# LayerNorm statistics of the conformer block computed from shifted values during the depthwise convolution

A Trainium2 kernel in raw Bass, reviewed for correctness before it was run.

## The reference

~~~python
import math
import jax, jax.numpy as jnp
from jax import lax
import numpy as np
D_MODEL = 1024
BATCH = 1
SEQ = 512
DEPTH = 2
N_A_LAYERS = DEPTH // 2
N_B_LAYERS = DEPTH - N_A_LAYERS
CONV_WIDTH = 31
D_FF = 2816
FFN_CONV_WIDTH = 3
N_HEADS = 8
HEAD_DIM = 64
V_DIM = 2 * HEAD_DIM
Q_BLOCK = 128
EPS = 1e-6
NEG_INF = -1e30
kernel_name = "yoco_conformer_diffattn_convffn"
def lambda_init_fn(layer_idx):
    return 0.8 - 0.6 * math.exp(-0.3 * layer_idx)
def rms_norm(x, g):
    xf = x.astype(jnp.float32)
    y = xf * lax.rsqrt(jnp.mean(xf * xf, axis=-1, keepdims=True) + EPS)
    return (y * g.astype(jnp.float32)).astype(x.dtype)
def layer_norm(x, g, b):
    xf = x.astype(jnp.float32)
    mu = jnp.mean(xf, axis=-1, keepdims=True)
    xc = xf - mu
    y = xc * lax.rsqrt(jnp.mean(xc * xc, axis=-1, keepdims=True) + EPS)
    return (y * g.astype(jnp.float32) + b.astype(jnp.float32)).astype(x.dtype)
def causal_depthwise_conv(u, w, b):
    width, c = w.shape
    y = lax.conv_general_dilated(
        u, w.reshape(width, 1, c).astype(u.dtype), window_strides=(1,),
        padding=[(width - 1, 0)], dimension_numbers=('NWC', 'WIO', 'NWC'),
        feature_group_count=c)
    return y + b.astype(u.dtype)
def conformer_conv_module(x, norm_g, pw1_w, pw1_b, dw_w, dw_b, ln_g, ln_b, pw2_w, pw2_b):
    h = rms_norm(x, norm_g)
    u = h @ pw1_w + pw1_b
    u = u[..., :D_MODEL] * jax.nn.sigmoid(u[..., D_MODEL:])
    u = causal_depthwise_conv(u, dw_w, dw_b)
    u = jax.nn.silu(layer_norm(u, ln_g, ln_b))
    return x + u @ pw2_w + pw2_b
def conv_ffn(x, norm_g, w_in, dw_w, dw_b, w_out):
    h = rms_norm(x, norm_g)
    u = causal_depthwise_conv(h @ w_in, dw_w, dw_b)
    gate, up = u[..., :D_FF], u[..., D_FF:]
    return x + (jax.nn.silu(gate) * up) @ w_out
def diff_attention(q, k, v, lam):
    b, s = q.shape[0], q.shape[1]
    nb = s // Q_BLOCK
    scale = HEAD_DIM ** -0.5
    q_blocks = jnp.moveaxis(q.reshape(b, nb, Q_BLOCK, N_HEADS, 2, HEAD_DIM), 1, 0)
    key_pos = jnp.arange(s)
    vf = v.astype(jnp.float32)
    def one_block(args):
        qb, start = args
        scores = jnp.einsum('bqhcd,bkhcd->bhcqk', qb, k,
                            preferred_element_type=jnp.float32) * scale
        q_pos = start + jnp.arange(Q_BLOCK)
        causal = key_pos[None, :] <= q_pos[:, None]
        probs = jax.nn.softmax(jnp.where(causal, scores, NEG_INF), axis=-1)
        diff = probs[:, :, 0] - lam * probs[:, :, 1]
        return jnp.einsum('bhqk,bkhe->bqhe', diff, vf)
    out = lax.map(one_block, (q_blocks, jnp.arange(nb) * Q_BLOCK))
    return jnp.moveaxis(out, 0, 1).reshape(b, s, N_HEADS, V_DIM)
def setup_inputs(seed: int = 0) -> dict:
    key = jax.random.key(seed)
    ks = iter(jax.random.split(key, 40))
    def nrm(shape, scale):
        return jax.random.normal(next(ks), shape, jnp.float32) * scale
    def gain(shape):
        return 1.0 + 0.05 * jax.random.normal(next(ks), shape, jnp.float32)
    na, nbl, d = N_A_LAYERS, N_B_LAYERS, D_MODEL
    qk_width = N_HEADS * 2 * HEAD_DIM
    v_width = N_HEADS * V_DIM
    return {
        "x": nrm((BATCH, SEQ, d), 1.0),
        "conv_norm_g": gain((na, d)),
        "conv_pw1_w": nrm((na, d, 2 * d), d ** -0.5),
        "conv_pw1_b": nrm((na, 2 * d), 0.02),
        "conv_dw_w": nrm((na, CONV_WIDTH, d), CONV_WIDTH ** -0.5),
        "conv_dw_b": nrm((na, d), 0.02),
        "conv_ln_g": gain((na, d)),
        "conv_ln_b": nrm((na, d), 0.02),
        "conv_pw2_w": nrm((na, d, d), d ** -0.5),
        "conv_pw2_b": nrm((na, d), 0.02),
        "kv_norm_g": gain((d,)),
        "w_k": nrm((d, qk_width), d ** -0.5),
        "w_v": nrm((d, v_width), d ** -0.5),
        "k_norm_g": gain((HEAD_DIM,)),
        "attn_norm_g": gain((nbl, d)),
        "w_q": nrm((nbl, d, qk_width), d ** -0.5),
        "q_norm_g": gain((nbl, HEAD_DIM)),
        "lambda_q1": nrm((nbl, HEAD_DIM), 0.1),
        "lambda_k1": nrm((nbl, HEAD_DIM), 0.1),
        "lambda_q2": nrm((nbl, HEAD_DIM), 0.1),
        "lambda_k2": nrm((nbl, HEAD_DIM), 0.1),
        "subln_g": gain((nbl, V_DIM)),
        "w_o": nrm((nbl, v_width, d), v_width ** -0.5),
        "ffn_norm_g": gain((DEPTH, d)),
        "ffn_w_in": nrm((DEPTH, d, 2 * D_FF), d ** -0.5),
        "ffn_dw_w": nrm((DEPTH, FFN_CONV_WIDTH, 2 * D_FF), FFN_CONV_WIDTH ** -0.5),
        "ffn_dw_b": nrm((DEPTH, 2 * D_FF), 0.02),
        "ffn_w_out": nrm((DEPTH, D_FF, d), D_FF ** -0.5),
    }
def reference(x, conv_norm_g, conv_pw1_w, conv_pw1_b, conv_dw_w, conv_dw_b, conv_ln_g, conv_ln_b,
              conv_pw2_w, conv_pw2_b, kv_norm_g, w_k, w_v, k_norm_g, attn_norm_g, w_q, q_norm_g,
              lambda_q1, lambda_k1, lambda_q2, lambda_k2, subln_g, w_o, ffn_norm_g, ffn_w_in,
              ffn_dw_w, ffn_dw_b, ffn_w_out):
    b, s, _ = x.shape
    for layer in range(DEPTH):
        if layer < N_A_LAYERS:
            i = layer
            x = conformer_conv_module(x, conv_norm_g[i], conv_pw1_w[i], conv_pw1_b[i], conv_dw_w[i],
                                      conv_dw_b[i], conv_ln_g[i], conv_ln_b[i], conv_pw2_w[i],
                                      conv_pw2_b[i])
        else:
            j = layer - N_A_LAYERS
            if j == 0:
                hk = rms_norm(x, kv_norm_g)
                k_sh = rms_norm((hk @ w_k).reshape(b, s, N_HEADS, 2, HEAD_DIM), k_norm_g)
                v_sh = (hk @ w_v).reshape(b, s, N_HEADS, V_DIM)
            lam_init = lambda_init_fn(layer)
            lam = (jnp.exp(jnp.sum(lambda_q1[j].astype(jnp.float32) * lambda_k1[j].astype(jnp.float32)))
                   - jnp.exp(jnp.sum(lambda_q2[j].astype(jnp.float32) * lambda_k2[j].astype(jnp.float32)))
                   + lam_init)
            h = rms_norm(x, attn_norm_g[j])
            q = rms_norm((h @ w_q[j]).reshape(b, s, N_HEADS, 2, HEAD_DIM), q_norm_g[j])
            o = diff_attention(q, k_sh, v_sh, lam)
            o = rms_norm(o, subln_g[j]) * (1.0 - lam_init)
            x = x + (o.reshape(b, s, N_HEADS * V_DIM) @ w_o[j].astype(jnp.float32)).astype(x.dtype)
        x = conv_ffn(x, ffn_norm_g[layer], ffn_w_in[layer], ffn_dw_w[layer], ffn_dw_b[layer],
                     ffn_w_out[layer])
    return x
_drawn_inputs = setup_inputs
def setup_inputs(seed=0):
    import zlib
    import numpy as np
    out = dict(_drawn_inputs(seed))
    spreads = {}
    factors = {'conv_ln_b': 2.674,
     'k_norm_g': 3.409,
     'attn_norm_g': 3.393,
     'q_norm_g': 2.799,
     'lambda_k1': 4.885,
     'lambda_q2': 5.458,
     'lambda_k2': 8.0,
     'ffn_dw_b': 2.812}
    for name, (base, spread) in spreads.items():
        noise = np.random.default_rng([zlib.crc32(name.encode()), seed]).standard_normal(out[name].shape)
        drawn = base * np.exp(spread * noise) if base else spread * noise
        out[name] = __import__('jax').numpy.asarray(drawn.astype(out[name].dtype))
    for name, factor in factors.items():
        out[name] = (out[name] * factor).astype(out[name].dtype)
    return out
~~~

## The kernel before

This version passed the check below.

Parts that the change does not touch are left out, as marked.

~~~python
import math
from contextlib import ExitStack, contextmanager
import numpy as np
import concourse.bass as bass
from concourse import mybir
F32 = mybir.dt.float32
F32R = mybir.dt.float32r
BF16 = mybir.dt.bfloat16
ALU = mybir.AluOpType
ACT = mybir.ActivationFunctionType
AX_X = mybir.AxisListType.X
P = 128
D = 1024
SEQ = 512
KT = D // P
TB = SEQ // P
TAPS = 31
D_FF = 2816
FT = D_FF // P
FTAPS = 3
HEADS = 8
HD = 64
VD = 2 * HD
EPS = 1e-6
NEG = -1e30
LAM_INIT = 0.8 - 0.6 * math.exp(-0.3)
RING = 2
SLOT = KT * 2 * P
TILE0 = 2
GROUPS = HEADS // 2
CHUNKS = [KT, KT, FT - 2 * KT]
DVE_TILES = [0, 1, 2, 3]
PE_TILES = [4, 5, 6, 7]
PHASES = 2
FIRST_PARAMS = 3 * KT
WARM = 14
OFFSETS = (TAPS + 1) // PHASES
BAND = (TAPS + 2) * HD
HALF_SEQ = SEQ // PHASES
PHASE_COLS = HALF_SEQ + OFFSETS - 1
BANDS = PHASES * len(PE_TILES)
PARAM_WIDTHS = [
    ("conv_norm_g", KT), ("pw1_b", 2 * KT), ("dw_w", KT * TAPS), ("dw_b", KT), ("ln_g", KT), ("ln_b", KT),
    ("pw2_b", KT), ("kv_norm_g", KT), ("attn_norm_g", KT), ("ffn_norm_g", 2 * KT), ("ffn_dw_w", 2 * 2 * FT * FTAPS),
    ("ffn_dw_b", 2 * 2 * FT), ("k_norm_g", 1), ("q_norm_g", 1), ("subln_g", 1),
]
PARAM_AT = {}
N_PARAMS = 0
for _name, _width in PARAM_WIDTHS:
    PARAM_AT[_name] = N_PARAMS
    N_PARAMS += _width
def unit_plan():
    first, widths = {}, []
    def phase(name, count, width=SLOT):
        first[name] = len(widths)
        widths.extend([width] * count)
    def ffn(layer):
# ... lines 58 to 68 left out
FIRST, WIDTHS, STARTS = unit_plan()
UNITS = len(WIDTHS)
SETS = [[3], [2, 0], [1]]
ORDER = [b for blocks in SETS for b in blocks]
PLACE = {b: ORDER.index(b) for b in ORDER}
SET_OF = {b: n for n, blocks in enumerate(SETS) for b in blocks}
COLUMN = {3: 0, 2: 0, 0: 3 * P, 1: 0}
TRI = {b: b * (b + 1) // 2 * P for b in ORDER}
def component(h, n, c):
    return 8 * h + 2 * PLACE[SETS[n][0]] + (c + 1) * len(SETS[n])
SLOTS = [["turn K"], [], ["turn C"], ["turn Q"], ["output"], ["score A"], ["norm output"], ["score B"],
         [], ["turn A", "turn output"], ["score C"], ["turn B"]]
LATE = ("turn C", "output", "norm output", "turn output")
LEAD = 20
WO_PAIRS = [2, 3, 0, 1]
PART = 5
HELD = 6
FILL = {q: [("part",) + divmod(n, PART) for n in (2 * q, 2 * q + 1)] for q in range(10)}
# ... lines 87 to 90 left out
PART_ADDED = {3: 0, 5: 1, 8: 2, 10: 3}
LETTER = {"A": 0, "B": 1, "C": 2}
# ... lines 93 to 105 left out
class Own:
    def __init__(self, engine, semaphore):
        self.engine, self.semaphore, self.base, self.count = engine, semaphore, 0, 0
    def mark(self, instruction):
        instruction.then_inc(self.semaphore, 1)
        self.count += 1
        return self.count
    def wait(self, count):
        self.engine.wait_ge(self.semaphore, self.base + count)
    @contextmanager
# ... lines 116 to 122 left out
def trunk(nc, x_t, stream, params, lambdas, out_t):
    with ExitStack() as ctx:
        def sb(name, shape, dtype=F32):
            return ctx.enter_context(nc.sbuf_tensor(name, shape, dtype))
        def sem(name):
            return ctx.enter_context(nc.semaphore(name))
        HOME = 2048
# ... lines 130 to 153 left out
        gq8 = small[:, 1:2]
        gsub = small[:, 2:3]
        neg_lam = small[:, 3:4]
        lam_sum = small[:, 4:6]
        lam_exp = small[:, 6:8]
        rs_t = small[:, 8:12]
        rs_t_in = small[:, 12:16]
        neg_max = small[:, 16:24]
        prob_sum = small[:, 24:32]
        inv = small[:, 108:124].rearrange("p (h b c) -> p h b c", h=2, c=2)
        ratio = small[:, 32:36]
        o_ms = small[:, 44:48]
        o_in = small[:, 48:52]
        o_scale = small[:, 52:56]
        half = small[:, 56:57]
        dw_b_sum = small[:, 57:58]
        dw_b_mean = small[:, 58:59]
        stat = small[:, 60:76]
        kq_scale = small[:, 76:92]
        sq, at = put("sq", area, [P, 2, SEQ])
        sq_sum, at = put("sq_sum", at, [P, SEQ])
        rs, at = put("rs", at, [P, SEQ])
        ms, own_area = put("ms", at, [P, SEQ])
        UP = SEQ + FTAPS - 1
        ffn_u, at = put("ffn_u", own_area, [P, 4, UP])
        ffn_t, at = put("ffn_t", at, [P, 4, SEQ])
        CP = SEQ + TAPS - 1
        conv_u, at = put("conv_u", conv_area, [P, KT, CP])
        u2, at = put("u2", at, [P, BANDS, PHASE_COLS])
        assert at <= area
        conv_a, at = put("conv_a", own_area, [P, 2, SEQ])
        conv_b, at = put("conv_b", at, [P, SEQ])
        conv_c, at = put("conv_c", at, [P, KT, SEQ])
        ln_sq, at = put("ln_sq", at, [P, 2, SEQ])
        band_sb, at = put("band_sb", at, [P, 2 * SLOT])
        zeros = band_sb[:, 2 * SLOT - BAND:2 * SLOT]
        neg_mean = conv_a[:, 0, :]
        lam_in, at = put("lam_in", at, [P, 4, HD])
        lam_prod, at = put("lam_prod", at, [P, 2, HD])
        v_hi, at = put("v_hi", area, [P, 2, TB, 2 * VD], F32R)
        v_lo, at = put("v_lo", at, [P, 2, TB, 2 * VD], F32R)
        k_sb, at = put("k_sb", at, [P, 2, TB, 2 * P])
        q_sb, at = put("q_sb", at, [P, 2, TB, 2 * P])
        kq_sq, at = put("kq_sq", at, [P, TB, 2 * P])
        kT_hi, at = put("kT_hi", at, [P, SEQ], F32R)
        kT_lo, at = put("kT_lo", at, [P, SEQ], F32R)
        qT_hi, at = put("qT_hi", at, [P, SEQ], F32R)
        qT_lo, at = put("qT_lo", at, [P, SEQ], F32R)
        dT_hi, at = put("dT_hi", at, [P, 10 * P], F32R)
        dT_lo, at = put("dT_lo", at, [P, 10 * P], F32R)
        prob, at = put("prob", at, [P, 2, 2, SEQ])
        o_sb, at = put("o_sb", at, [P, TB, VD])
        bank = [ctx.enter_context(nc.psum_tensor(f"bank{n}", [P, SEQ], F32)) for n in range(8)]
        CONV = (4, 5, 6)
        BIAS = 3
        VAR = 0
        band = nc.dram_tensor("band", (len(PE_TILES), P, BAND), F32, kind="Internal").ap()
        NORM = 7
        WO_LAST = (4, 5, 6, 2)
        par_in = sem("par_in")
        par_rest = sem("par_rest")
        lam_in_sem = sem("lam_in")
        x_in = [sem(f"x_in{n}") for n in range(KT)]
        w_in = [sem(f"w_in{n}") for n in range(RING)]
        w_first = sem("w_first")
        w_first_hi = sem("w_first_hi")
        w_first_lo = sem("w_first_lo")
        w_hi_done = sem("w_hi_done")
        w_hi_part = sem("w_hi_part")
        w_lo_done = sem("w_lo_done")
        tiles = sem("tiles")
# ... lines 225 to 244 left out
        a_hi_done = sem("a_hi_done")
        a_lo_done = sem("a_lo_done")
        c_g = sem("c_g")
        c_sig = sem("c_sig")
        c_u = sem("c_u")
        pad_done = sem("pad_done")
        c_tap = sem("c_tap")
        c_done = sem("c_done")
        zeros_set = sem("zeros_set")
        band_zero = [sem(f"band_zero{n}") for n in range(2)]
        band_set = sem("band_set")
        band_in = [sem(f"band_in{n}") for n in range(4)]
        band_used = sem("band_used")
        band_out = sem("band_out")
        u_split = sem("u_split")
        bias_summed = sem("bias_summed")
        bias_mm = sem("bias_mm")
        mean_mm = sem("mean_mm")
        xc_done = sem("xc_done")
        xc_sq = sem("xc_sq")
        var_mm = sem("var_mm")
        var_ms = sem("var_ms")
        var_rs = sem("var_rs")
        y_n = sem("y_n")
        y_s = sem("y_s")
        v_half = sem("v_half")
        v_hi_s = sem("v_hi_s")
        kq_squared = sem("kq_squared")
        kq_summed = sem("kq_summed")
        kq_rooted = sem("kq_rooted")
        kq_normed = sem("kq_normed")
        turned = sem("turned")
        turned_hi = sem("turned_hi")
        turned_lo = sem("turned_lo")
        s_done = sem("s_done")
        m_done = sem("m_done")
        e_done = sem("e_done")
        d_done = sem("d_done")
# ... lines 283 to 301 left out
        XG = {"conv": 0, "ffn0": KT, "kqv": 2 * KT, "ffn1": 3 * KT}
        SQ = XG
# ... lines 304 to 311 left out
        def _(sp):
# ... lines 313 to 320 left out
            sp.dma_start(lam_in, lambdas).then_inc(lam_in_sem, 16)
            def fill(tile):
                sp.dma_start(bass.AP(band.tensor, tile * P * BAND, [[BAND, P], [1, BAND]]), zeros).then_inc(band_zero[tile // 2], 16)
            def load_band(n):
                tile, h = divmod(n, 2)
# ... lines 326 to 329 left out
            def scatter(pair):
                sp.wait_ge(band_zero[pair], 32)
                for i in (2 * pair, 2 * pair + 1):
                    for h in range(2):
                        sp.dma_start(bass.AP(band.tensor, (i * P + h * HD) * BAND + HD, [[BAND + 1, HD], [HD, TAPS]]),
                                     bass.AP(params.tensor, h * HD * N_PARAMS + PARAM_AT["dw_w"] + PE_TILES[i] * TAPS,
                                             [[N_PARAMS, HD], [1, TAPS]]),
                                     allow_slow_non_contiguous=True).then_inc(band_set, 16)
            sp.wait_ge(zeros_set, 1)
            for n in range(RING, KT, RING):
# ... lines 340 to 345 left out
                else:
                    scatter((n - 2 * RING) // RING)
            sp.wait_ge(band_set, 32 * len(PE_TILES))
            for n in range(2):
                sp.wait_ge(w_lo_done, KT - RING + n + 1)
# ... lines 351 to 385 left out
        def _(pool):
# ... lines 387 to 413 left out
            def dense(g, q):
# ... lines 415 to 417 left out
                if q in (5, 8):
                    u = q // 8
                    pool.wait_ge(kq_summed, 2 * g + u + 1)
                    own.wait(own.mark(pool.tensor_scalar(kq_scale, stat, 1.0 / HD, EPS, ALU.mult, ALU.add)))
                    own.wait(own.mark(power(kq_scale, kq_scale, [P, 4 * TB])))
                    by_block = kq_scale.rearrange("p (b c) -> p b c", c=4)
                    pool.tensor_tensor(by_block, by_block, rs_t.rearrange("p (b c) -> p b c", c=1).broadcast_to([P, TB, 4]),
                                       ALU.mult).then_inc(kq_rooted, 1)
            def step(h, name):
                if name == "output":
                    pool.wait_ge(o_squared, h + 1)
                    own.wait(own.mark(pool.tensor_scalar(o_in, o_ms, 1.0 / VD, EPS, ALU.mult, ALU.add)))
                    own.wait(own.mark(power(o_in, o_in, [P, TB])))
                    pool.tensor_tensor(o_scale, o_in, inv[:, h % 2, :, 0], ALU.mult).then_inc(o_root, 1)
            attention_schedule(dense, step)
        @block.scalar
        def _(act):
            places = iter(range(92, 108))
            def fetch_table(function):
                at = next(places)
                act.activation(small[:, at:at + 1], eps, function)
# ... lines 439 to 442 left out
            def split_gained(n, parts):
# ... lines 444 to 447 left out
                for k in (2 * part + i for part in parts for i in range(2)):
                    cols = slice(k * 2 * P, (k + 1) * 2 * P)
                    got = act.activation(w_hi[:, j, cols], w_raw[:, j, cols], ACT.Copy, scale=p(row_gain[n], k))
                    if k % 2:
                        got.then_inc(w_hi_part, 1)
            def xg_tile(stage, k, square=True):
                scale = p(gains[stage][0], gains[stage][1] + k) if gains[stage] else 1.0
                act.activation(xg_hi[:, k, :], x[:, k, :], ACT.Copy, scale=scale).then_inc(xg_hi_done, 1)
                if square:
                    act.wait_ge(sq_added, SQ[stage] + k + 1)
                    act.activation(sq[:, k % 2, :], x[:, k, :], ACT.Square).then_inc(sq_done, 1)
            def mean_square(stage_n):
                if stage_n:
                    fetch_table(ACT.Sqrt)
                act.wait_ge(norm_mm, stage_n + 1)
                act.activation(ms, bank[NORM][:, :], ACT.Sqrt, bias=eps, scale=1.0 / D).then_inc(norm_ms, 1)
                fetch_table(ACT.Silu if stage_n else ACT.Sigmoid)
            act.wait_ge(dve_const, 1)
# ... lines 466 to 469 left out
            def first_square(k):
                act.wait_ge(sq_added, SQ["conv"] + k + 1)
                act.activation(sq[:, k % 2, :], x[:, k, :], ACT.Square).then_inc(sq_done, 1)
            squares = {4: (0, 1), 5: (2,), 6: (3,)}
            for k in range(KT):
# ... lines 475 to 487 left out
            for m in range(KT):
                act.wait_ge(c_g, m + 1)
                act.activation(conv_a[:, 1, :], conv_a[:, 1, :], ACT.Sigmoid, bias=p("pw1_b", KT + m)).then_inc(c_sig, 1)
                if 0 < m < KT - 2:
                    split_weights(m + 2, m % RING)
                act.wait_ge(c_u, m + 1)
                if m in PE_TILES:
                    act.wait_ge(pad_done, 1)
                    n = 2 * (m - PE_TILES[0])
                    for h in range(2):
                        for r in range(PHASES):
                            got = act.activation(u2[r * HD:(r + 1) * HD, n + h, :],
                                                 conv_u[h * HD:(h + 1) * HD, m, r:CP:PHASES], ACT.Copy)
                    got.then_inc(u_split, 1)
                else:
                    act.activation(conv_c[:, m, :], conv_u[:, m, 0:SEQ], ACT.Identity, bias=p("dw_b", m),
                                   scale=p("dw_w", m * TAPS)).then_inc(c_tap, 1)
            for n in range(BANDS):
                tile, h = divmod(n, 2)
                act.wait_ge(band_used, n + 1)
                for e in range(PHASES):
                    got = act.activation(conv_c[h * HD:(h + 1) * HD, PE_TILES[tile], e:SEQ:PHASES],
                                         bank[CONV[n % len(CONV)]][(1 - e) * HD:(2 - e) * HD, 0:HALF_SEQ], ACT.Copy)
                got.then_inc(band_out, 1)
                if n in (2, 3):
                    split_weights(KT + n % 2, n % 2)
            fetch_table(ACT.Sqrt)
            for k in range(KT):
                act.wait_ge(xc_done, k + 1)
                if k >= 2:
                    act.wait_ge(var_mm, k - 1)
                act.activation(ln_sq[:, k % 2, :], conv_c[:, k, :], ACT.Square).then_inc(xc_sq, 1)
            act.wait_ge(var_mm, KT)
            act.activation(ms, bank[VAR][:, :], ACT.Sqrt, bias=eps, scale=1.0 / D).then_inc(var_ms, 1)
            fetch_table(ACT.Silu)
            for k in range(KT):
                act.wait_ge(y_n, k + 1)
                act.activation(conv_c[:, k, :], conv_c[:, k, :], ACT.Silu, bias=p("ln_b", k),
                               scale=p("ln_g", k)).then_inc(y_s, 1)
                act.wait_ge(y_s, k + 1)
                act.activation(act_hi[:, k, :], conv_c[:, k, :], ACT.Copy).then_inc(a_hi_done, 1)
            def residual_units(first, count, stage, ahead=1):
                for u in range(count):
                    n = first + u
                    split = n + ahead
                    if split in row_gain:
                        pass
                    elif split < UNITS and n not in (FIRST["pw2"], FIRST["wo"], FIRST["wo"] + 1, FIRST["wo"] + 2):
                        split_weights(split, split % RING)
# ... lines 537 to 545 left out
            def ffn(layer, next_stage):
                for c, count in enumerate(CHUNKS):
# ... lines 548 to 553 left out
                    def unit(i, j):
                        n, f, t = n0 + j + 2 * i, f0 + j + 2 * i, t0 + j + 2 * i
                        for s in range(2):
# ... lines 557 to 559 left out
                            act.activation(ffn_t[:, 2 * j + s, :], ffn_u[:, 2 * j + s, FTAPS - 1:UP], ACT.Identity,
                                           bias=p("ffn_dw_b", at + t),
                                           scale=p("ffn_dw_w", (at + t) * FTAPS + FTAPS - 1)).then_inc(tap0, 1)
                        act.wait_ge(taps_done, 2 * f + 1)
                        act.activation(ffn_t[:, 2 * j, :], ffn_t[:, 2 * j, :], ACT.Silu).then_inc(silu_done, 1)
# ... lines 565 to 575 left out
            def dense(g, q):
# ... lines 577 to 601 left out
                if g == 0 and q == 1:
                    act.wait_ge(norm_mm, 3)
                    act.activation(rs_t_in, bank[NORM][:, 0:TB], ACT.Sqrt, bias=eps, scale=1.0 / D).then_inc(norm_ms, 1)
                if u < 2 and part % 2 == 1:
                    act.wait_ge(tiles, TILE0 + 2 * n + part // 2 + 1)
# ... lines 607 to 658 left out
        def _(dve):
# ... lines 660 to 673 left out
            def xg_lo_tile(stage, k):
                scale = p(gains[stage][0], gains[stage][1] + k) if gains[stage] else 1.0
                dve.wait_ge(xg_hi_done, XG[stage] + k + 1)
                dve.scalar_tensor_tensor(out=xg_lo[:, k, :], in0=x[:, k, :], scalar=scale,
                                         in1=xg_hi[:, k, :].bitcast(F32), op0=ALU.mult, op1=sub).then_inc(xg_lo_done, 1)
            own.mark(dve.memset(ones[:, :], 1.0))
            dve.memset(conv_u[:, :, 0:TAPS - 1], 0.0).then_inc(pad_done, 1)
            n = own.mark(dve.memset(eps, EPS))
            own.wait(n)
            dve.sem_inc(banks_free, RING)
            dve.sem_inc(a_lo_done, 2)
# ... lines 685 to 691 left out
            def add_square(stage, k):
                at = SQ[stage]
                dve.wait_ge(sq_done, at + k + 1)
                if k == 1:
                    dve.tensor_tensor(sq_sum, sq[:, 0, :], sq[:, 1, :], ALU.add).then_inc(sq_added, 2)
                else:
                    dve.wait_ge(sq_added, 2 + at + k)
                    dve.tensor_tensor(sq_sum, sq_sum, sq[:, k % 2, :], ALU.add).then_inc(sq_added, 1)
            for k in range(KT):
                dve.wait_ge(x_in[k], 16)
# ... lines 702 to 709 left out
            def inverse_root(n):
                dve.wait_ge(norm_ms, n)
                dve.reciprocal(rs, ms).then_inc(norm_rs, 1)
                dve.wait_ge(norm_rs, n)
            inverse_root(1)
            taps = [(n, t) for n in range(len(DVE_TILES)) for t in range(1, TAPS + 1)]
            last = [None, None]
            def convolve(count):
                for n, t in taps[:count]:
                    m = DVE_TILES[n]
                    if t == TAPS:
                        own.wait(last[0])
                        own.wait(last[1])
                        last[1] = None
                        dve.tensor_tensor(conv_c[:, m, :], conv_c[:, m, :], conv_b, ALU.add).then_inc(c_done, 1)
                        continue
                    src = conv_u[:, m, t:t + SEQ]
                    w = p("dw_w", m * TAPS + t)
                    which = t % 2
                    if t == 1:
                        dve.wait_ge(c_u, m + 1)
                        if n:
                            dve.wait_ge(c_done, n)
                        last[1] = own.mark(dve.tensor_scalar(conv_b, src, w, None, ALU.mult))
                        continue
                    if t == 2:
                        dve.wait_ge(c_tap, n + 1)
                    else:
                        own.wait(last[which])
                    chain = conv_b if which else conv_c[:, m, :]
                    last[which] = own.mark(dve.scalar_tensor_tensor(out=chain, in0=src, scalar=w, in1=chain,
                                                                    op0=ALU.mult, op1=ALU.add))
                del taps[:count]
            for m in range(KT):
# ... lines 744 to 748 left out
                dve.wait_ge(tiles, TILE0 + 2 * m + 2)
                dve.tensor_tensor(conv_a[:, 1, :], bank[2 * j + 1][:, :], rs, ALU.mult).then_inc(c_g, 1)
                if m == 0:
                    split_weights(2, 0)
                else:
                    convolve(2)
                own.wait(a)
                dve.wait_ge(c_sig, m + 1)
                dve.sem_inc(banks_free, 1)
                if m == 0:
                    dve.wait_ge(par_rest, 16)
                dve.scalar_tensor_tensor(out=conv_u[:, m, TAPS - 1:CP], in0=conv_a[:, 0, :], scalar=p("pw1_b", m),
                                         in1=conv_a[:, 1, :], op0=ALU.add, op1=ALU.mult).then_inc(c_u, 1)
                convolve(4)
                if 0 < m < KT - 2:
                    split_weights(m + 2, j)
            convolve(4)
            dve.tensor_reduce(dw_b_sum, p("dw_b", PE_TILES[0], len(PE_TILES)), AX_X, ALU.add).then_inc(bias_summed, 1)
            dve.wait_ge(lam_in_sem, 16)
            own.wait(own.mark(dve.tensor_tensor(lam_prod, lam_in[:, 0:2], lam_in[:, 2:4], ALU.mult)))
            dve.tensor_reduce(lam_sum, lam_prod, AX_X, ALU.add).then_inc(lam_summed, 1)
            own.mark(dve.tensor_scalar(gq8, p("q_norm_g"), HD ** -0.5, None, ALU.mult))
            own.mark(dve.tensor_scalar(gsub, p("subln_g"), 1.0 - LAM_INIT, None, ALU.mult))
            convolve(16)
            split_weights(KT, 0)
            dve.wait_ge(bias_mm, 1)
            own.mark(dve.tensor_scalar(dw_b_mean, bank[BIAS][:, 0:1], -1.0 / D, None, ALU.mult))
            convolve(12)
            split_weights(KT + 1, 1)
            convolve(len(taps))
            dve.wait_ge(mean_mm, 1)
            dve.wait_ge(c_done, len(DVE_TILES))
            dve.wait_ge(band_out, BANDS)
            own.wait(own.mark(dve.tensor_scalar(neg_mean, bank[NORM][:, :], -1.0 / D, dw_b_mean, ALU.mult, ALU.add)))
            for k in range(KT):
                if k in DVE_TILES:
                    xc = dve.tensor_tensor(conv_c[:, k, :], conv_c[:, k, :], neg_mean, ALU.add)
                else:
                    xc = dve.scalar_tensor_tensor(out=conv_c[:, k, :], in0=conv_c[:, k, :], scalar=p("dw_b", k), in1=neg_mean,
                                                  op0=ALU.add, op1=ALU.add)
                xc.then_inc(xc_done, 1)
            dve.wait_ge(var_ms, 1)
            dve.reciprocal(rs, ms).then_inc(var_rs, 1)
            dve.wait_ge(var_rs, 1)
            dve.wait_ge(xc_done, KT)
            for k in range(KT + 1):
                if k < KT:
                    dve.tensor_tensor(conv_c[:, k, :], conv_c[:, k, :], rs, ALU.mult).then_inc(y_n, 1)
                if k >= 1:
                    dve.wait_ge(a_hi_done, k)
                    dve.tensor_tensor(act_lo[:, k - 1, :], conv_c[:, k - 1, :], act_hi[:, k - 1, :].bitcast(F32),
                                      sub).then_inc(a_lo_done, 1)
            def residual_units(first, stage, bias=None):
                for u in range(KT // 2):
                    n = first + u
                    if n + 1 in row_gain:
                        split_gained(n + 1, range(4))
                    elif n + 1 < UNITS and n not in (FIRST["wo"], FIRST["wo"] + 1, FIRST["wo"] + 2, FIRST["pw2"]):
                        split_weights(n + 1, (n + 1) % RING)
                    for j in range(2):
                        k = 2 * u + j
                        dve.wait_ge(tiles, TILE0 + 2 * n + j + 1)
                        b = bank[2 * (n % RING) + j][:, :]
# ... lines 812 to 826 left out
                    else:
                        own.wait(own.count)
                    dve.sem_inc(banks_free, 1)
            residual_units(FIRST["pw2"], "ffn0", "pw2_b")
            def ffn(layer, next_stage):
                own.wait(own.mark(dve.memset(ffn_u[:, :, 0:FTAPS - 1], 0.0)))
                split_weights(FIRST["in", layer, 0] + 1, 1)
                inverse_root(2 if layer == 0 else 4)
                for c, count in enumerate(CHUNKS):
                    n0 = FIRST["in", layer, c]
                    f0 = layer * FT + sum(CHUNKS[:c])
                    t0 = sum(CHUNKS[:c])
                    def unit(i, j, split=True):
                        n, f, t = n0 + j + 2 * i, f0 + j + 2 * i, t0 + j + 2 * i
                        for s in range(2):
# ... lines 842 to 844 left out
                            w = (layer * 2 * FT + s * FT + t) * FTAPS
                            dve.tensor_tensor(u[:, FTAPS - 1:UP], bank[2 * j + s][:, :], rs, ALU.mult).then_inc(u_done, 1)
                            if s == 0 and split:
                                split_weights(n + 1, 1 - j)
# ... lines 849 to 851 left out
                            dve.wait_ge(tap0, 2 * f + s + 1)
                            own.wait(own.mark(dve.scalar_tensor_tensor(
                                out=v, in0=u[:, 1:1 + SEQ], scalar=p("ffn_dw_w", w + 1), in1=v,
                                op0=ALU.mult, op1=ALU.add)))
                            dve.scalar_tensor_tensor(out=v, in0=u[:, 0:SEQ], scalar=p("ffn_dw_w", w), in1=v,
                                                     op0=ALU.mult, op1=ALU.add).then_inc(taps_done, 1)
                        dve.wait_ge(taps_done, 2 * f + 2)
                        dve.wait_ge(silu_done, f + 1)
                        dve.tensor_tensor(v, v, ffn_t[:, 2 * j, :], ALU.mult).then_inc(prod_done, 1)
                        dve.wait_ge(a_hi_done, KT + f + 1)
                        dve.tensor_tensor(act_lo[:, bass.ds(t - t0, 1), :], v.rearrange("p (a b) -> p a b", a=1),
                                          act_hi[:, bass.ds(t - t0, 1), :].bitcast(F32), sub).then_inc(a_lo_done, 1)
                    first = 0
                    if c == 0:
# ... lines 866 to 873 left out
            def dense(g, q):
                if g == GROUPS:
                    if q == 2:
                        split_weights(FIRST["wo"] + 1, 1)
                    if q in PART_ADDED:
                        tile = PART_ADDED[q]
                        dve.wait_ge(part_done, tile + 1)
                        dve.tensor_tensor(x[:, 4 + tile, :], bank[tile][:, :], x[:, 4 + tile, :], ALU.add).then_inc(part_added, 1)
                    if q in (6, 7, 11, 12):
                        j, half = divmod((6, 7, 11, 12).index(q), 2)
# ... lines 884 to 964 left out
            def step(h, name):
                if name == "turn K":
                    dve.wait_ge(turned_hi, 2 * h + 1)
                    dve.scalar_tensor_tensor(out=kT_lo[:, :], in0=bank[7][:, :], scalar=p("k_norm_g"),
                                             in1=kT_hi[:, :].bitcast(F32), op0=ALU.mult, op1=sub).then_inc(turned_lo, 1)
                elif name == "turn Q":
                    dve.wait_ge(turned_hi, 2 * h + 2)
                    dve.scalar_tensor_tensor(out=qT_lo[:, :], in0=bank[6][:, :], scalar=gq8,
                                             in1=qT_hi[:, :].bitcast(F32), op0=ALU.mult, op1=sub).then_inc(turned_lo, 1)
                elif name == "norm output":
                    dve.wait_ge(o_root, h + 1)
                    dve.tensor_tensor(o_sb[:, :, :], bank[7][:, :].rearrange("p (b d) -> p b d", d=VD),
                                      o_scale.rearrange("p (b d) -> p b d", d=1).broadcast_to([P, TB, VD]),
                                      ALU.mult).then_inc(o_normed, 1)
                elif name == "turn output":
                    dve.wait_ge(oT_h, h + 1)
                    dve.scalar_tensor_tensor(out=act_lo[:, h, :], in0=bank[7][:, :], scalar=gsub,
                                             in1=act_hi[:, h, :].bitcast(F32), op0=ALU.mult, op1=sub).then_inc(oT_l, 1)
                elif name == "score A":
                    maxima(h, 0)
# ... lines 985 to 1002 left out
        def _(pe):
# ... lines 1004 to 1010 left out
            def begin(n):
                pe.wait_ge(w_lo_done, n + 1)
                pe.wait_ge(banks_free, n + 1)
            def unit(n, j, hi, lo, count, late=0, ready=None, between=None, at=None, begun=False, each=None):
                if begun:
                    pe.wait_ge(w_first_lo, 1)
# ... lines 1017 to 1034 left out
            def square_sum(stage_n):
                pe.wait_ge(sq_added, 2 + KT * (stage_n + 1))
                pe.matmul(bank[NORM][:, :], ones[:, :], sq_sum, start=True, stop=True).then_inc(norm_mm, 1)
            def square_add(k):
                pe.wait_ge(sq_done, SQ["ffn1"] + k + 1)
                pe.matmul(bank[NORM][:, :], ones[:, :], sq[:, k % 2, :], start=(k == 0), stop=(k == KT - 1),
                          skip_group_check=True).then_inc(norm_mm if k == KT - 1 else sq_added, 1)
            def xg_ready(stage):
                return lambda k: pe.wait_ge(xg_lo_done, XG[stage] + k + 1)
            pe.wait_ge(dve_const, 1)
            pe.wait_ge(const_ready, 4)
            pe.sem_inc(tiles, TILE0)
            for _ in range(WARM):
                pe.matmul(bank[0][:, 0:P], ident[:, :], ones[:, :], start=True, stop=True)
            def first_ready(k):
                if k == KT // 2:
                    begin(0)
                xg_ready("conv")(k)
            unit(0, 0, xg_hi, xg_lo, KT, 4, first_ready, begun=True)
            unit(1, 1, xg_hi, xg_lo, KT, between=lambda: square_sum(0), at=1)
            with pe.Fori(1, KT // 2) as i:
                for j in range(2):
                    unit(2 * i + j, j, xg_hi, xg_lo, KT)
            def mean(m, start=False, stop=False):
                return pe.matmul(bank[NORM][:, :], ones[:, :], conv_c[:, m, :], start=start, stop=stop, skip_group_check=True)
            for n in range(BANDS):
                tile, h = divmod(n, 2)
                pe.wait_ge(u_split, tile + 1)
                pe.wait_ge(band_in[band_slot(n)], band_count(n))
                if n >= len(CONV):
                    pe.wait_ge(band_out, n - len(CONV) + 1)
                for o in range(OFFSETS):
                    got = pe.matmul(bank[CONV[n % len(CONV)]][:, 0:HALF_SEQ], band_home(n)[:, o * P:(o + 1) * P],
                                    u2[:, n, o:o + HALF_SEQ], start=o == 0, stop=o == OFFSETS - 1, skip_group_check=True)
                got.then_inc(band_used, 1)
                if n == 1:
                    pe.wait_ge(bias_summed, 1)
                    pe.wait_ge(banks_free, RING + KT)
                    pe.matmul(bank[BIAS][:, 0:1], ones[:, :], dw_b_sum, start=True, stop=True,
                              skip_group_check=True).then_inc(bias_mm, 1)
                if h == 1:
                    if tile < len(DVE_TILES) - 1:
                        pe.wait_ge(c_done, tile + 1)
                        mean(DVE_TILES[tile], start=tile == 0)
                    if tile:
                        pe.wait_ge(band_out, 2 * tile)
                        mean(PE_TILES[tile - 1])
            pe.wait_ge(c_done, len(DVE_TILES))
            mean(DVE_TILES[-1])
            pe.wait_ge(band_out, BANDS)
            mean(PE_TILES[-1], stop=True).then_inc(mean_mm, 1)
            for k in range(KT):
                pe.wait_ge(xc_sq, k + 1)
                pe.matmul(bank[VAR][:, :], ones[:, :], ln_sq[:, k % 2, :], start=k == 0, stop=k == KT - 1).then_inc(var_mm, 1)
            def residual_units(first, hi, lo, count, late, ready):
                unit(first, 0, hi, lo, count, late, ready)
                unit(first + 1, 1, hi, lo, count)
                unit(first + 2, 0, hi, lo, count)
                unit(first + 3, 1, hi, lo, count)
            residual_units(FIRST["pw2"], act_hi, act_lo, KT, KT, lambda k: pe.wait_ge(a_lo_done, 2 + k + 1))
            def ffn(layer):
                hi, lo = xg_hi, xg_lo
                for c, count in enumerate(CHUNKS):
                    n0 = FIRST["in", layer, c]
                    i0 = 0
                    if c == 0:
                        if layer == 0:
                            unit(n0, 0, hi, lo, KT, 2, xg_ready("ffn0"), lambda: square_sum(1), KT - 3)
                        else:
# ... lines 1104 to 1112 left out
            def dense(g, q):
                if g == GROUPS:
                    for kind, tile, k in FILL.get(q, []):
# ... lines 1116 to 1122 left out
                        elif kind == "held":
                            if k == 0:
                                pe.wait_ge(part_added, tile + 1)
                                pe.wait_ge(w_lo_done, FIRST["wo"] + RING + tile // 2 + 1)
                            passes(bank[tile][:, :], tile // 2, tile % 2, k, act_hi, act_lo, 0, KT - 1, wo_hi, wo_lo)
                        else:
# ... lines 1129 to 1160 left out
            def scores(h, n):
# ... lines 1162 to 1172 left out
                for c in range(2):
                    for b in SETS[n]:
                        pe.matmul(block(c, b)[:, b * P:(b + 1) * P], ident16[:, :], mask16[:, :], start=False, stop=True,
                                  skip_group_check=True).then_inc(s_done, 1)
            def step(h, name):
                g, r = divmod(h, 2)
# ... lines 1179 to 1259 left out
def kernel(**inputs):
# ... lines 1261 to 1281 left out
    args = [nc.dram_tensor(n, a.shape, F32, kind="ExternalInput").ap() for n, a in arrays.items()]
    out = nc.dram_tensor("out_t", (D, SEQ), F32, kind="ExternalOutput").ap()
# ... lines 1284 to 1287 left out
~~~

## The change

The LayerNorm statistics move into the convolution phase instead of following it. Each position is shifted by the mean of channel tiles 0, 1 and 2. Shifted tiles are squared and summed as they finish, and the true mean and variance come from a small correction. The variance, square root and reciprocal run on a [128, 4] layout, and a ones-times-diagonal matmul broadcasts the reciprocal root to all partitions.

~~~diff
--- before.py
+++ after.py
@@ -38,8 +38,10 @@
 BAND = (TAPS + 2) * HD
 HALF_SEQ = SEQ // PHASES
 PHASE_COLS = HALF_SEQ + OFFSETS - 1
 BANDS = PHASES * len(PE_TILES)
+LN_ORDER = [0, 1, 2, 4, 5, 6, 3, 7]
+LN_FIRST = 3
 PARAM_WIDTHS = [
     ("conv_norm_g", KT), ("pw1_b", 2 * KT), ("dw_w", KT * TAPS), ("dw_b", KT), ("ln_g", KT), ("ln_b", KT),
     ("pw2_b", KT), ("kv_norm_g", KT), ("attn_norm_g", KT), ("ffn_norm_g", 2 * KT), ("ffn_dw_w", 2 * 2 * FT * FTAPS),
     ("ffn_dw_b", 2 * 2 * FT), ("k_norm_g", 1), ("q_norm_g", 1), ("subln_g", 1),
@@ -165,10 +167,13 @@
         o_ms = small[:, 44:48]
         o_in = small[:, 48:52]
         o_scale = small[:, 52:56]
         half = small[:, 56:57]
-        dw_b_sum = small[:, 57:58]
-        dw_b_mean = small[:, 58:59]
+        ln_d = small[:, 60:64]
+        ln_d2 = small[:, 64:68]
+        ln_v = small[:, 68:72]
+        ln_s = small[:, 72:76]
+        ln_r = small[:, 76:80]
         stat = small[:, 60:76]
         kq_scale = small[:, 76:92]
         sq, at = put("sq", area, [P, 2, SEQ])
         sq_sum, at = put("sq_sum", at, [P, SEQ])
@@ -186,9 +191,14 @@
         conv_c, at = put("conv_c", at, [P, KT, SEQ])
         ln_sq, at = put("ln_sq", at, [P, 2, SEQ])
         band_sb, at = put("band_sb", at, [P, 2 * SLOT])
         zeros = band_sb[:, 2 * SLOT - BAND:2 * SLOT]
-        neg_mean = conv_a[:, 0, :]
+        neg_shift = conv_a[:, 0, :]
+        xs = sq
+        sum_first = sq_sum
+        sum_rest = ms
+        neg_mean = rs
+        ln_diag = conv_b.rearrange("p (b d) -> p b d", d=P)
         lam_in, at = put("lam_in", at, [P, 4, HD])
         lam_prod, at = put("lam_prod", at, [P, 2, HD])
         v_hi, at = put("v_hi", area, [P, 2, TB, 2 * VD], F32R)
         v_lo, at = put("v_lo", at, [P, 2, TB, 2 * VD], F32R)
@@ -204,10 +214,12 @@
         prob, at = put("prob", at, [P, 2, 2, SEQ])
         o_sb, at = put("o_sb", at, [P, TB, VD])
         bank = [ctx.enter_context(nc.psum_tensor(f"bank{n}", [P, SEQ], F32)) for n in range(8)]
         CONV = (4, 5, 6)
-        BIAS = 3
-        VAR = 0
+        STAT = 3
+        REST = 2
+        DELTA = 0
+        RSTD = 6
         band = nc.dram_tensor("band", (len(PE_TILES), P, BAND), F32, kind="Internal").ap()
         NORM = 7
         WO_LAST = (4, 5, 6, 2)
         par_in = sem("par_in")
@@ -256,16 +268,20 @@
         band_in = [sem(f"band_in{n}") for n in range(4)]
         band_used = sem("band_used")
         band_out = sem("band_out")
         u_split = sem("u_split")
-        bias_summed = sem("bias_summed")
-        bias_mm = sem("bias_mm")
-        mean_mm = sem("mean_mm")
-        xc_done = sem("xc_done")
-        xc_sq = sem("xc_sq")
-        var_mm = sem("var_mm")
-        var_ms = sem("var_ms")
-        var_rs = sem("var_rs")
+        first_summed = sem("first_summed")
+        shift_mm = sem("shift_mm")
+        xs_done = sem("xs_done")
+        xs_sq = sem("xs_sq")
+        sq_stat = sem("sq_stat")
+        rest_summed = sem("rest_summed")
+        rest_stat = sem("rest_stat")
+        delta_mm = sem("delta_mm")
+        var_done = sem("var_done")
+        std_done = sem("std_done")
+        diag_done = sem("diag_done")
+        rstd_mm = sem("rstd_mm")
         y_n = sem("y_n")
         y_s = sem("y_s")
         v_half = sem("v_half")
         v_hi_s = sem("v_hi_s")
@@ -501,8 +517,13 @@
                     got.then_inc(u_split, 1)
                 else:
                     act.activation(conv_c[:, m, :], conv_u[:, m, 0:SEQ], ACT.Identity, bias=p("dw_b", m),
                                    scale=p("dw_w", m * TAPS)).then_inc(c_tap, 1)
+            def shifted_square(i):
+                act.wait_ge(xs_done, i + 1)
+                if i >= 2:
+                    act.wait_ge(sq_stat, i - 1)
+                act.activation(ln_sq[:, i % 2, :], xs[:, i % 2, :], ACT.Square).then_inc(xs_sq, 1)
             for n in range(BANDS):
                 tile, h = divmod(n, 2)
                 act.wait_ge(band_used, n + 1)
                 for e in range(PHASES):
@@ -510,16 +531,16 @@
                                          bank[CONV[n % len(CONV)]][(1 - e) * HD:(2 - e) * HD, 0:HALF_SEQ], ACT.Copy)
                 got.then_inc(band_out, 1)
                 if n in (2, 3):
                     split_weights(KT + n % 2, n % 2)
-            fetch_table(ACT.Sqrt)
-            for k in range(KT):
-                act.wait_ge(xc_done, k + 1)
-                if k >= 2:
-                    act.wait_ge(var_mm, k - 1)
-                act.activation(ln_sq[:, k % 2, :], conv_c[:, k, :], ACT.Square).then_inc(xc_sq, 1)
-            act.wait_ge(var_mm, KT)
-            act.activation(ms, bank[VAR][:, :], ACT.Sqrt, bias=eps, scale=1.0 / D).then_inc(var_ms, 1)
+                for i in {3: (0, 1), 4: (2, 3), 5: (4, 5)}.get(n, ()):
+                    shifted_square(i)
+                if n == BANDS - 2:
+                    fetch_table(ACT.Sqrt)
+            shifted_square(KT - 2)
+            shifted_square(KT - 1)
+            act.wait_ge(var_done, 1)
+            act.activation(ln_s, ln_v, ACT.Sqrt, bias=eps).then_inc(std_done, 1)
             fetch_table(ACT.Silu)
             for k in range(KT):
                 act.wait_ge(y_n, k + 1)
                 act.activation(conv_c[:, k, :], conv_c[:, k, :], ACT.Silu, bias=p("ln_b", k),
@@ -762,39 +783,84 @@
                 convolve(4)
                 if 0 < m < KT - 2:
                     split_weights(m + 2, j)
             convolve(4)
-            dve.tensor_reduce(dw_b_sum, p("dw_b", PE_TILES[0], len(PE_TILES)), AX_X, ALU.add).then_inc(bias_summed, 1)
             dve.wait_ge(lam_in_sem, 16)
             own.wait(own.mark(dve.tensor_tensor(lam_prod, lam_in[:, 0:2], lam_in[:, 2:4], ALU.mult)))
             dve.tensor_reduce(lam_sum, lam_prod, AX_X, ALU.add).then_inc(lam_summed, 1)
             own.mark(dve.tensor_scalar(gq8, p("q_norm_g"), HD ** -0.5, None, ALU.mult))
             own.mark(dve.tensor_scalar(gsub, p("subln_g"), 1.0 - LAM_INIT, None, ALU.mult))
-            convolve(16)
+            def shift(i):
+                k = LN_ORDER[i]
+                if i >= 2:
+                    dve.wait_ge(xs_sq, i - 1)
+                if k in PE_TILES:
+                    dve.wait_ge(band_out, 2 * (k - PE_TILES[0]) + 2)
+                    got = dve.scalar_tensor_tensor(out=xs[:, i % 2, :], in0=conv_c[:, k, :], scalar=p("dw_b", k), in1=neg_shift,
+                                                   op0=ALU.add, op1=ALU.add)
+                else:
+                    dve.wait_ge(c_done, k + 1)
+                    got = dve.tensor_tensor(xs[:, i % 2, :], conv_c[:, k, :], neg_shift, ALU.add)
+                got.then_inc(xs_done, 1)
+            def add_rest(i):
+                dve.wait_ge(xs_done, i + 1)
+                other = sum_rest if i > LN_FIRST + 1 else xs[:, (i - 1) % 2, :]
+                if i > LN_FIRST + 1:
+                    dve.wait_ge(rest_summed, i - LN_FIRST - 1)
+                dve.tensor_tensor(sum_rest, other, xs[:, i % 2, :], ALU.add).then_inc(rest_summed, 1)
+            convolve(sum(n < LN_FIRST for n, t in taps))
+            dve.wait_ge(c_done, LN_FIRST)
+            own.wait(own.mark(dve.tensor_tensor(sum_first, conv_c[:, 0, :], conv_c[:, 1, :], ALU.add)))
+            dve.tensor_tensor(sum_first, sum_first, conv_c[:, 2, :], ALU.add).then_inc(first_summed, 1)
+            convolve(6)
             split_weights(KT, 0)
-            dve.wait_ge(bias_mm, 1)
-            own.mark(dve.tensor_scalar(dw_b_mean, bank[BIAS][:, 0:1], -1.0 / D, None, ALU.mult))
-            convolve(12)
+            dve.wait_ge(shift_mm, 1)
+            own.wait(own.mark(dve.tensor_scalar(neg_shift, bank[NORM][:, :], -1.0 / (LN_FIRST * P), None, ALU.mult)))
+            shift(0)
+            shift(1)
+            convolve(4)
+            shift(2)
+            shift(3)
+            convolve(4)
+            shift(4)
+            add_rest(4)
+            convolve(4)
+            shift(5)
+            add_rest(5)
             split_weights(KT + 1, 1)
             convolve(len(taps))
-            dve.wait_ge(mean_mm, 1)
-            dve.wait_ge(c_done, len(DVE_TILES))
-            dve.wait_ge(band_out, BANDS)
-            own.wait(own.mark(dve.tensor_scalar(neg_mean, bank[NORM][:, :], -1.0 / D, dw_b_mean, ALU.mult, ALU.add)))
-            for k in range(KT):
+            shift(6)
+            add_rest(6)
+            shift(7)
+            add_rest(7)
+            def centre(k):
                 if k in DVE_TILES:
-                    xc = dve.tensor_tensor(conv_c[:, k, :], conv_c[:, k, :], neg_mean, ALU.add)
-                else:
-                    xc = dve.scalar_tensor_tensor(out=conv_c[:, k, :], in0=conv_c[:, k, :], scalar=p("dw_b", k), in1=neg_mean,
-                                                  op0=ALU.add, op1=ALU.add)
-                xc.then_inc(xc_done, 1)
-            dve.wait_ge(var_ms, 1)
-            dve.reciprocal(rs, ms).then_inc(var_rs, 1)
-            dve.wait_ge(var_rs, 1)
-            dve.wait_ge(xc_done, KT)
+                    return own.mark(dve.tensor_tensor(conv_c[:, k, :], conv_c[:, k, :], neg_mean, ALU.add))
+                return own.mark(dve.scalar_tensor_tensor(out=conv_c[:, k, :], in0=conv_c[:, k, :], scalar=p("dw_b", k), in1=neg_mean,
+                                                         op0=ALU.add, op1=ALU.add))
+            dve.wait_ge(rest_stat, 1)
+            own.wait(own.mark(dve.tensor_scalar(ln_d, bank[REST][:, 0:TB], 1.0 / D, None, ALU.mult)))
+            own.wait(own.mark(dve.tensor_tensor(ln_d2, ln_d, ln_d, ALU.mult)))
+            dve.wait_ge(sq_stat, KT)
+            own.wait(own.mark(dve.scalar_tensor_tensor(out=ln_v, in0=bank[STAT][:, 0:TB], scalar=1.0 / D, in1=ln_d2,
+                                                       op0=ALU.mult, op1=sub)))
+            dve.tensor_scalar(ln_v, ln_v, 0.0, None, ALU.max).then_inc(var_done, 1)
+            dve.wait_ge(delta_mm, 1)
+            own.wait(own.mark(dve.scalar_tensor_tensor(out=neg_mean, in0=bank[DELTA][:, :], scalar=-1.0 / D, in1=neg_shift,
+                                                       op0=ALU.mult, op1=ALU.add)))
+            dve.wait_ge(std_done, 1)
+            own.wait(own.mark(dve.reciprocal(ln_r, ln_s)))
+            dve.tensor_tensor(ln_diag, ident[:, :].rearrange("p (b d) -> p b d", b=1).broadcast_to([P, TB, P]),
+                              ln_r.rearrange("p (b d) -> p b d", d=1).broadcast_to([P, TB, P]), ALU.mult).then_inc(diag_done, 1)
+            ahead = 3
+            centred = [centre(k) for k in range(ahead)]
+            dve.wait_ge(rstd_mm, 1)
             for k in range(KT + 1):
                 if k < KT:
-                    dve.tensor_tensor(conv_c[:, k, :], conv_c[:, k, :], rs, ALU.mult).then_inc(y_n, 1)
+                    own.wait(centred[k])
+                    dve.tensor_tensor(conv_c[:, k, :], conv_c[:, k, :], bank[RSTD][:, :], ALU.mult).then_inc(y_n, 1)
+                if k + ahead < KT:
+                    centred.append(centre(k + ahead))
                 if k >= 1:
                     dve.wait_ge(a_hi_done, k)
                     dve.tensor_tensor(act_lo[:, k - 1, :], conv_c[:, k - 1, :], act_hi[:, k - 1, :].bitcast(F32),
                                       sub).then_inc(a_lo_done, 1)
@@ -1054,10 +1120,14 @@
             unit(1, 1, xg_hi, xg_lo, KT, between=lambda: square_sum(0), at=1)
             with pe.Fori(1, KT // 2) as i:
                 for j in range(2):
                     unit(2 * i + j, j, xg_hi, xg_lo, KT)
-            def mean(m, start=False, stop=False):
-                return pe.matmul(bank[NORM][:, :], ones[:, :], conv_c[:, m, :], start=start, stop=stop, skip_group_check=True)
+            def square_stat(i):
+                pe.wait_ge(xs_sq, i + 1)
+                for t in range(TB):
+                    got = pe.matmul(bank[STAT][:, t:t + 1], ln_sq[:, i % 2, t * P:(t + 1) * P], ones[:, 0:1],
+                                    start=(i == 0 and t == 0), stop=(i == KT - 1), skip_group_check=True)
+                got.then_inc(sq_stat, 1)
             for n in range(BANDS):
                 tile, h = divmod(n, 2)
                 pe.wait_ge(u_split, tile + 1)
                 pe.wait_ge(band_in[band_slot(n)], band_count(n))
@@ -1066,27 +1136,24 @@
                 for o in range(OFFSETS):
                     got = pe.matmul(bank[CONV[n % len(CONV)]][:, 0:HALF_SEQ], band_home(n)[:, o * P:(o + 1) * P],
                                     u2[:, n, o:o + HALF_SEQ], start=o == 0, stop=o == OFFSETS - 1, skip_group_check=True)
                 got.then_inc(band_used, 1)
-                if n == 1:
-                    pe.wait_ge(bias_summed, 1)
+                if n == 3:
+                    pe.wait_ge(first_summed, 1)
+                    pe.matmul(bank[NORM][:, :], ones[:, :], sum_first, start=True, stop=True).then_inc(shift_mm, 1)
                     pe.wait_ge(banks_free, RING + KT)
-                    pe.matmul(bank[BIAS][:, 0:1], ones[:, :], dw_b_sum, start=True, stop=True,
-                              skip_group_check=True).then_inc(bias_mm, 1)
-                if h == 1:
-                    if tile < len(DVE_TILES) - 1:
-                        pe.wait_ge(c_done, tile + 1)
-                        mean(DVE_TILES[tile], start=tile == 0)
-                    if tile:
-                        pe.wait_ge(band_out, 2 * tile)
-                        mean(PE_TILES[tile - 1])
-            pe.wait_ge(c_done, len(DVE_TILES))
-            mean(DVE_TILES[-1])
+                for i in {4: (0, 1), 5: (2, 3), 6: (4, 5), 7: (6,)}.get(n, ()):
+                    square_stat(i)
+            pe.wait_ge(rest_summed, KT - LN_FIRST - 1)
+            for t in range(TB):
+                got = pe.matmul(bank[REST][:, t:t + 1], sum_rest[:, t * P:(t + 1) * P], ones[:, 0:1],
+                                start=(t == 0), stop=True, skip_group_check=True)
+            got.then_inc(rest_stat, 1)
+            square_stat(KT - 1)
+            pe.matmul(bank[DELTA][:, :], ones[:, :], sum_rest, start=True, stop=True).then_inc(delta_mm, 1)
+            pe.wait_ge(diag_done, 1)
             pe.wait_ge(band_out, BANDS)
-            mean(PE_TILES[-1], stop=True).then_inc(mean_mm, 1)
-            for k in range(KT):
-                pe.wait_ge(xc_sq, k + 1)
-                pe.matmul(bank[VAR][:, :], ones[:, :], ln_sq[:, k % 2, :], start=k == 0, stop=k == KT - 1).then_inc(var_mm, 1)
+            pe.matmul(bank[RSTD][:, :], ones[:, :], ln_diag.rearrange("p b d -> p (b d)"), start=True, stop=True).then_inc(rstd_mm, 1)
             def residual_units(first, hi, lo, count, late, ready):
                 unit(first, 0, hi, lo, count, late, ready)
                 unit(first + 1, 1, hi, lo, count)
                 unit(first + 2, 0, hi, lo, count)
~~~

## The check

The check is the build for the chip, then a run in the instruction-level simulator with its race detector on. The run must end, and the outputs must be finite and agree with the reference within bounds. The ways it can end:

A. it passes
B. a data race: two accesses to the same memory (SBUF, PSUM or DRAM) that nothing orders, a PSUM bank conflict among them
C. a semaphore race: a wait that different increments can meet, or an increment or clear that is not ordered with a wait and can change what the wait sees
D. deadlock or hang: instructions wait on each other for ever, whether the build finds the cycle, the simulator stops, or the run times out
E. NaN or inf turns up in an output or on the way
F. wrong values: finite, but they differ from the reference by more than the check allows
G. a read of memory that was never written or still holds another tile's data, or an access out of bounds
H. the build refuses the kernel: no space, an operand or instruction that the hardware rules do not allow, or a check of the builder such as low-precision accumulation
I. the chip stops the program with an error

## The review, before the run

**Algebra.** `neg_shift` is minus the mean over 384 channels, so the shifted sum over tiles 0, 1 and 2 is zero up to rounding. The total is therefore `sum_rest` over tiles 4, 5, 6, 3 and 7. Mean = shift + `sum_rest`/D, and variance = E[xs²] − d², clamped at zero. Tiles 0–3 already hold `dw_b`; tiles 4–7 get it in both `shift` and `centre`. Column t, partition p of the statistics is position 128t+p. `ident` times `ln_r`, summed by `ones`, returns to that order.

**Cross-engine waits, followed in order.**
- PE after band 3 needs `first_summed`. DVE reaches it with taps of tiles 0–2 only, so no later band is involved.
- DVE then runs `split_weights(KT, 0)`, whose ACT half is at n=2, before PE's wait.
- ACT at n=3 waits `xs_done` 1 and 2, which need only `shift_mm`.
- PE at n=4 needs `band_out` 2 and `xs_sq` 1 and 2. At n=5 it needs `xs_sq` 3 and 4; `shift(3)` needs `band_out` 2.
- ACT at n=5 posts `band_out` 6 before `shifted_square(5)`. That square needs `shift(5)`, which waits for `band_out` 6.
- PE at n=7 waits `xs_sq` 7. ACT gives it after its own n=7 copy, and `band_used` 8 precedes that wait on PE.
- The tail runs `rest_summed` 4, `rest_stat`, `sq_stat` 8, `var_done`, `std_done`, `diag_done`, `rstd_mm`. No cycle was found.

**Counts.** `add_rest` runs for i=4..7, giving 4 = `KT - LN_FIRST - 1`. There are eight shifts, eight squares and eight `sq_stat`. Of 124 tap steps, 72 are done before the new section. Then come 21, 6 and three fours, leaving 13 for the last call.

**Buffer reuse.**
- `xs` (old `sq`): `shift(i)` waits `xs_sq` i−1. `add_rest` for a slot is issued before the slot is rewritten, with own-semaphore waits between.
- `ln_sq`: ACT waits `sq_stat` i−1 before writing the slot again.
- `sum_first` (`sq_sum`) and `sum_rest` (`ms`): their earlier readers finished before `inverse_root(1)` returned.
- `neg_mean` (`rs`): written after the last gating multiply, and read only by `centre`, whose marks are awaited.
- `ln_diag` (`conv_b`): `shift(6)` waits `c_done` 4, the last read of `conv_b`. `rstd_mm` covers PE's read before the FFN memset.
- `ident` on DVE: PE waited `const_ready`, and DVE follows PE through `tiles` and `shift_mm`.
- `ln_*` columns overlap `stat` and `kq_scale`, which belong to attention, much later.

**PSUM.** Banks 0, 2 and 3 are first taken after `pe.wait_ge(banks_free, RING + KT)`. Bank 6 is taken after `band_out` 8. Bank 7 is taken after the earlier norm was read. In bank 3 only `i == 0 and t == 0` has start. The Trainium skill's PSUM page says the first matmul clears the written-bits of the whole bank, so columns 1–3 overwrite on their first pass and accumulate afterwards. Bank 2 follows the same rule. The next pw2 matmuls wait for `a_lo_done`, after DVE has read banks 0, 2 and 3.

**Same-engine reads after writes.** `ln_d`, `ln_d2`, `ln_v`, `ln_r`, `neg_shift`, `neg_mean` and every centred tile have an own wait. `sum_rest` uses `rest_summed`.

**Operands.** Each DVE instruction has at most one PSUM input. Matmul operands are 128×128 or 128×512 against `ones`. There are twelve new semaphores for eight removed, and no new SBUF.

**Least trusted.** `split_weights(KT + 1, 1)` on DVE now sits behind `shift(5)`, hence behind band 5. The sync queue's lines after `sp.wait_ge(w_lo_done, KT - RING + n + 1)` are not shown. It would hang only if the load of band 4 or 5 stood behind `w_lo_done` 10. Those bands are needed far earlier than the weights that wait frees, so that order is unlikely. The middle-dimension broadcast of `ident` is a smaller doubt.

Chances: A 0.81, B 0.05, C 0.01, D 0.06, E 0.01, F 0.03, G 0.01, H 0.02, I 0.00.

Forecast: A.

## The result

The version passed the check. It also gave the right result on a Trainium2 chip.

## Why

The version passed, so the explanation is which orderings and which algebra hold.

**The three-engine interleave.** This is the riskiest place, because ACT, DVE and PE now wait on each other inside the band loop.
- In the ACT loop, the copy with `got.then_inc(band_out, 1)` stands before the `shifted_square(i)` calls of the same trip.
- `shift(5)` is channel tile 6, so it waits for `band_out` 6. ACT posts that at n=5, before it waits for `xs_done` 6 in `shifted_square(5)`.
- Had square 5 been listed at n=4, ACT would have waited for `xs_done` 6 while the post DVE needs stood one trip later in ACT's own code. That would hang.
- On PE, `band_used` for a trip is posted before that trip's `square_stat` calls. `square_stat(6)` follows band 7, so ACT can leave its loop before it supplies `xs_sq` 7.

**Two-slot buffers.**
- `ln_sq` is protected by `act.wait_ge(sq_stat, i - 1)`, which covers the matmuls on square i−2.
- `xs` is protected from ACT's read by `dve.wait_ge(xs_sq, i - 1)`.
- DVE's own `add_rest` reads come earlier on the same engine. Convolution steps that wait on later marks, or the next `rest_summed` wait, lie between them and the rewrite.
- `add_rest(4)` sums slots 1 and 0 (channel tiles 4 and 5). The next three calls add tiles 6, 3 and 7. That makes four increments, equal to `KT - LN_FIRST - 1`.

**Centring in place.** `centre(k)` overwrites `conv_c`. The old mean matmuls, which read `conv_c` on PE, are gone. In the printed code the other readers before Silu are all on DVE (convolution steps, shifts, sums and the multiply by the reciprocal root), and `shift(7)` has already waited for `band_out` 8. A mean matmul left on PE would have had to finish before DVE's `centre` of the tile it reads.

**Accumulation in bank 3.** Thirty-two matmuls write four columns, and only `start=(i == 0 and t == 0)` sets the start flag. The Trainium skill's PSUM page says that flag clears the written-bits of the whole bank on the quadrants written. Columns 1 to 3 therefore overwrite on their first pass and add afterwards. With `start=(i == 0)`, each start would have cleared the earlier columns' bits. The second tile would then have replaced the first in columns 0 to 2, making the variance too small there. In bank 2 each column gets one matmul. Columns 1 to 3 carry no start flag there and overwrite because the matmul on column 0 cleared their bits.

**Handing over the banks.** PE passes `pe.wait_ge(banks_free, RING + KT)` (10) at n=3, before any statistics matmul uses banks 0, 2 and 3. The same count also satisfies `begin` for the first two pw2 units. What protects DVE's reads of banks 0, 2 and 3 from pw2 is therefore a data path. PE waits for `diag_done`, posted after those reads, before the `RSTD` matmul and so before pw2; the `a_lo_done` waits come later still.

**Same-engine read after write.** The small `ln_*` columns are awaited with `own.wait(own.mark(...))` or through a round trip to another engine. Centred tiles use `own.wait(centred[k])`, and `sum_rest` uses `rest_summed`.

**The numbers.**
- The shift is the mean of channel tiles 0 to 2, so their shifted sum is zero up to rounding, and `sum_rest` over the other five gives the mean correction.
- The variance subtracts the squared correction and is clamped at zero.
- The statistics sit at partition p, column t for position 128t+p. The ones-by-diagonal matmul returns the reciprocal roots in position order along the free dimension.

**Not settled.** `load_band`, `split_weights` and most of the sync queue are left out. That moving `split_weights(KT + 1, 1)` behind band 5 blocks nothing is shown by the pass, not by a printed line. No variant with a wait removed was run, so the slips above are not run. The margin of the variance to the bound is not shown.

## On a chip

The version also gave the right result on a Trainium2 chip, so the written-bit use in bank 3 and the order of the engines held there. The Trainium skill's VectorE page says a same-engine read after write without a semaphore can return stale data on the chip, which the own-waits in the code guard against. One right run does not show every timing, and nothing shown measures the chip's error in this square root.

## The review in hindsight

The forecast was right. The deciding step was following the waits trip by trip, above all "ACT at n=5 posts `band_out` 6 before `shifted_square(5)`", together with the reading of `i == 0 and t == 0` as the only start in bank 3.

One doubt can be stated more narrowly. The review spoke of a band load standing behind `w_lo_done` 10. The printed wait, `KT - RING + n + 1`, asks only for 7 and 8. Units 3 to 7 are split inside the gating loop, before the moved call, so that line could not depend on it. Only lines left out could.

The numerics were argued by algebra alone. The review gave no size for the cancellation in subtracting `ln_d2`, though the partial-mean shift should keep the subtracted term small and the clamp keeps the variance from going negative.

## What to carry to other kernels

When a reduction moves into a loop that several engines share, write out each engine's posts and waits per trip. Check that on each engine every post stands in code order before any wait of that engine that depends on it. When the accumulations of several columns of one PSUM bank are open at once on the same quadrants, check that no matmul after the first carries the start flag and that the first covers every quadrant the later ones write, because that flag clears the written-bits of the whole bank on the quadrants it writes. Where a bank's free count is already satisfied, find the data dependency that protects the last read.
